# A change to a kernel

A Trainium2 kernel in raw Bass. Each change is traced through the code before it is run; then its result is given, and at the end why.

## The inputs

From the reference program:

~~~python
D_MODEL = 2048
BATCH = 1
SEQ = 512
DEPTH = 1
HEAD_DIM = 128
DN_HEADS = 6
DIL_HEADS = 4
NSA_HEADS = 6
DN_WIDTH = DN_HEADS * HEAD_DIM
DIL_WIDTH = DIL_HEADS * HEAD_DIM
NSA_WIDTH = NSA_HEADS * HEAD_DIM
MIX_WIDTH = DN_WIDTH + DIL_WIDTH + NSA_WIDTH
DN_CONV = 4
DN_CHUNK = 64
DT_MIN = 1e-3
DT_MAX = 1e-1
DIL_PATTERNS = ((128, 1), (512, 4), (2048, 16))
NSA_KV_GROUPS = 2
NSA_Q_PER_KV = NSA_HEADS // NSA_KV_GROUPS
CMP_LEN = 32
CMP_STRIDE = 16
CMP_HIDDEN = 256
SLC_BLOCK = 64
SLC_TOPK = 16
SLC_LOCAL = 2
SLC_Q_BLOCK = 32
WIN = 512
NSA_KV_COLS = 3 * 2 * NSA_KV_GROUPS * HEAD_DIM
NSA_GATE_COLS = 3 * NSA_HEADS
IN_COLS = 3 * DN_WIDTH + DN_WIDTH + 2 * DN_HEADS + 3 * DIL_WIDTH + NSA_WIDTH + NSA_KV_COLS + NSA_GATE_COLS
REL_BUCKETS = 32
REL_MAX_DIST = 2048
N_BIAS_HEADS = DIL_HEADS + NSA_HEADS
D_FF = 5632
FFN_CONV = 3
Q_BLOCK = 128
EPS = 1e-6
NEG = -1e30
kernel_name = 'hybrid_deltanet_dilated_nsa_convffn'
_drawn_inputs = setup_inputs
def setup_inputs(seed: int = 0) -> dict:
    key = jax.random.key(seed)
    ks = jax.random.split(key, 17)
    f32 = jnp.float32
    L = DEPTH
    def nrm(k, shape, scale):
        return jax.random.normal(k, shape, f32) * scale
    dt = jnp.exp(jax.random.uniform(ks[5], (L, DN_HEADS), f32, minval=math.log(DT_MIN), maxval=math.log(DT_MAX)))
    return {
        'x': nrm(ks[0], (BATCH, SEQ, D_MODEL), 1.0),
        'norm1_g': 1.0 + nrm(ks[1], (L, D_MODEL), 0.02),
        'w_in': nrm(ks[2], (L, D_MODEL, IN_COLS), D_MODEL ** -0.5),
        'dn_conv': nrm(ks[3], (L, DN_CONV, 3 * DN_WIDTH), DN_CONV ** -0.5),
        'dn_a_log': jnp.log(jax.random.uniform(ks[4], (L, DN_HEADS), f32, minval=1.0, maxval=16.0)),
        'dn_dt_bias': dt + jnp.log(-jnp.expm1(-dt)),
        'dn_norm_g': 1.0 + nrm(ks[6], (L, HEAD_DIM), 0.02),
        'cmp_pos': nrm(ks[7], (L, 2, CMP_LEN, HEAD_DIM), 0.02),
        'cmp_w1': nrm(ks[8], (L, 2, CMP_LEN * HEAD_DIM, CMP_HIDDEN), (CMP_LEN * HEAD_DIM) ** -0.5),
        'cmp_w2': nrm(ks[9], (L, 2, CMP_HIDDEN, HEAD_DIM), CMP_HIDDEN ** -0.5),
        'w_out': nrm(ks[10], (L, MIX_WIDTH, D_MODEL), MIX_WIDTH ** -0.5),
        'norm2_g': 1.0 + nrm(ks[11], (L, D_MODEL), 0.02),
        'ffn_up': nrm(ks[12], (L, D_MODEL, 2 * D_FF), D_MODEL ** -0.5),
        'ffn_conv': nrm(ks[13], (L, FFN_CONV, 2 * D_FF), FFN_CONV ** -0.5),
        'ffn_down': nrm(ks[14], (L, D_FF, D_MODEL), D_FF ** -0.5),
        'rel_bias': nrm(ks[15], (N_BIAS_HEADS, REL_BUCKETS), 0.2),
        'final_g': 1.0 + nrm(ks[16], (D_MODEL,), 0.02),
    }
def setup_inputs(seed=0):
    import zlib
    import numpy as np
    out = dict(_drawn_inputs(seed))
    spreads = {}
    factors = {'norm1_g': 4.112,
     'dn_norm_g': 7.334,
     'cmp_pos': 64.0,
     'norm2_g': 12.345,
     'final_g': 8.441,
     'rel_bias': 4.345}
    for name, (base, spread) in spreads.items():
        noise = np.random.default_rng([zlib.crc32(name.encode()), seed]).standard_normal(out[name].shape)
        drawn = base * np.exp(spread * noise) if base else spread * noise
        out[name] = jnp.asarray(drawn.astype(out[name].dtype))
    for name, factor in factors.items():
        out[name] = (out[name] * factor).astype(out[name].dtype)
    return out
~~~

## The kernel

This version passes the check below. Parts that the changes do not touch are left out, as marked.

~~~python
import math
from contextlib import ExitStack, contextmanager
from itertools import islice
import numpy as np
import concourse.bass as bass
from concourse import mybir
F32 = mybir.dt.float32
F32R = mybir.dt.float32r
ALU = mybir.AluOpType
ACT = mybir.ActivationFunctionType
AX = mybir.AxisListType
P = 128
SEQ = 512
D_MODEL = 2048
HD = 128
TB = SEQ // P
KT = D_MODEL // P
DN_H, DIL_H, NSA_H, NSA_G = 6, 4, 6, 2
NSA_R = NSA_H // NSA_G
CHUNK = 128
N_CHUNK = SEQ // CHUNK
D_FF = 5632
FT = D_FF // P
GT = 4
N_GROUP = FT // GT
CMP_LEN, CMP_STRIDE, CMP_HID = 32, 16, 256
N_CMP = (SEQ - CMP_LEN) // CMP_STRIDE + 1
BUCKETS, REL_MAX = 32, 2048
EPS = 1e-6
# ... lines 30 to 32 left out
QW = 512
RING = 8
AHEAD = 4
# ... lines 36 to 45 left out
class Count:
    def __init__(self):
        self.n, self.reg, self.per = 0, None, 0
    def at(self, k=0, div=1, scale=1):
        v = scale * ((self.n + k) // div)
        return v if self.reg is None else self.reg * (scale * self.per // div) + v
    def enter(self, reg, per):
        self.reg, self.per, self.first = reg, per, self.n
# ... lines 54 to 57 left out
def repeat(engine, times, *counts):
    with engine.Fori(0, times) as i:
        for c, per, _ in counts:
            c.enter(i, per)
        yield i
    for c, per, name in counts:
        c.leave(times, name)
def bc(ap, n):
    return ap[:, :, None].to_broadcast([ap.shape[0], ap.shape[1], n])
def program(nc, t):
    with ExitStack() as ctx:
        def sem(name):
            return ctx.enter_context(nc.semaphore(name))
        def sb(c, name, shape, dt=F32):
            return c.enter_context(nc.sbuf_tensor(name, shape, dt))
        h_hi = sb(ctx, "h_hi", [P, KT, SEQ], F32R)
        h_lo = sb(ctx, "h_lo", [P, KT, SEQ], F32R)
        w_raw = sb(ctx, "w_raw", [P, 2, 4 * QW])
        w_hi = sb(ctx, "w_hi", [P, RING, QW], F32R)
        w_lo = sb(ctx, "w_lo", [P, RING, QW], F32R)
        cst = sb(ctx, "cst", [P, N_CST, P])
        eps_t = sb(ctx, "eps_t", [P, 1])
        one_t = sb(ctx, "one_t", [P, 1])
        bank = [ctx.enter_context(nc.psum_tensor(f"bank{i}", [P, QW], F32)) for i in range(8)]
        PB, W = bank[:4], bank[4:]
        ident, ones = cst[:, K_ID, :], cst[:, K_ONE, :]
        ob = [sb(ctx, f"head_out{g}", [P, SEQ]) for g in range(NSA_G)]
# ... lines 85 to 89 left out
        lo_done = sem("lo_done")
        q_used = sem("q_used")
        pe_q, act_q, dve_q, sp_u = Count(), Count(), Count(), Count()
        def load_unit(sp):
            if sp_u.n >= 2:
                sp.wait_ge(lo_done, sp_u.at(-1, scale=4))
            u = sp_u.at()
            s = sp_u.n % 2
            src = t["weights"][u, :, :] if sp_u.reg is None else t["weights"][bass.ds(u, 1), :, :]
            if sp_u.reg is not None:
                src = src.rearrange("u p n -> p (u n)")
            sp.dma_start(w_raw[:, s, :], src).then_inc(raw_in[s], 16)
            sp_u.n += 1
# ... lines 103 to 117 left out
        def split_hi(act, n=1):
            for _ in range(n):
                act.wait_ge(raw_in[(act_q.n // 4) % 2], act_q.at(8, div=8, scale=16))
                if act_q.n >= RING:
                    act.wait_ge(q_used, act_q.at(1 - RING))
                nc.scalar.activation(w_hi[:, act_q.n % RING, :], raw_quarter(act_q), ACT.Copy)\
                    .then_inc(hi_done, 1)
                act_q.n += 1
        def split_lo(dve, n=1):
            for _ in range(n):
                dve.wait_ge(hi_done, dve_q.at(1))
                s = dve_q.n % RING
                nc.vector.tensor_tensor(w_lo[:, s, :], raw_quarter(dve_q), w_hi[:, s, :].bitcast(F32),
                                        ALU.subtract).then_inc(lo_done, 1)
                dve_q.n += 1
        dve_chain, act_chain = sem("dve_chain"), sem("act_chain")
# ... lines 134 to 137 left out
        def settle(dve):
            dve.wait_ge(dve_chain, dve_c.at())
        def link(dve, ins):
            step(ins)
            settle(dve)
        def astep(ins):
            ins.then_inc(act_chain, 1)
            act_c.n += 1
        def asettle(act):
            act.wait_ge(act_chain, act_c.at())
# ... lines 148 to 160 stand in the diff
                pe_q.n += 1
        def filler(pe, units, before=None, first=0):
            steps = iter([(u, kt) for u in range(first, units) for kt in range(KT)])
            def fill(n):
# ... lines 165 to 168 left out
            return fill
        tok = sb(ctx, "tok", [P, DN_H, 5, TB])
        r_row, r_col = sb(ctx, "rms_row", [P, SEQ]), sb(ctx, "rms_col", [P, TB])
        gate = sb(ctx, "gate", [P, 3 * NSA_H, TB])
# ... lines 173 to 236 stand in the diff
            for h in heads:
                src = bass.AP(tensor=row_d, offset=h * YLEN, ap=[[0, P], [1, YLEN]])
                sp.dma_start(rows_d.ap()[h, :, :], src).then_inc(rows_in, 16)
        def load_table(sp, tab, heads, width):
# ... lines 241 to 245 left out
        ss_ps = sem("x_ss_ps")
# ... lines 247 to 250 left out
        bias_in = sem("bias_in")
        with ExitStack() as c1, nc.Block() as block:
            xt, sq = sb(c1, "x_t", [P, KT, SEQ]), sb(c1, "x_squares", [P, KT, SEQ])
            g1 = sb(c1, "n1_g", [P, KT])
            x_in = [sem(f"x_in{i}") for i in range(len(X_PIECES))]
            first_in = [sem(f"first_in{i}") for i in range(4)]
            g1_in, const_ready, xh_hi, xh_lo, sq_a, ss_v = (
                sem(n) for n in ("n1_g_in", "const_ready", "x_hi", "x_lo", "x_sq", "x_ss"))
            @block.sync
            def _(sp):
                def x_piece(i):
                    a, e = X_PIECES[i]
                    sp.dma_start(xt[:, a:e, :], t["x_t"][:, a:e, :]).then_inc(x_in[i], 16)
# ... lines 264 to 281 left out
            def _(pool):
                nc.gpsimd.memset(eps_t[:], EPS).then_inc(const_ready, 1)
                nc.gpsimd.memset(one_t[:], 1.0).then_inc(const_ready, 1)
            @block.scalar
            def _(act):
# ... lines 287 to 305 left out
            def _(dve):
# ... lines 307 to 324 left out
            def _(pe):
                for u in range(2):
                    for kt in range(KT):
                        if u == 0:
                            pe.wait_ge(xh_lo, kt + 1)
                        project(pe, u, kt)
                pe.wait_ge(const_in, 16)
                pe.wait_ge(ss_v, 3)
                for k in range(4):
                    m = nc.tensor.matmul(W[3][:], ones, sq[:, k, :], start=(k == 0), stop=(k == 3))
                m.then_inc(ss_ps, 1)
        with ExitStack() as c2, nc.Block() as block:
# ... lines 337 to 343 left out
            ssq, rms = sb(c2, "dn_ssq", [P, TB]), sb(c2, "dn_rms", [P, TB])
# ... lines 345 to 410 left out
            def small_act(act):
# ... lines 412 to 415 left out
                astep(nc.scalar.activation(eb[:], sk[:, :, 0:DN_H].rearrange("p b h -> p h b"), ACT.Exp,
                                           scale=-1.0))
                astep(nc.scalar.activation(gate[:], sk[:, :, 2 * DN_H:].rearrange("p b c -> p c b"), ACT.Exp,
                                           scale=-1.0))
# ... lines 420 to 502 left out
                        m = nc.tensor.matmul(W[1][:, c], LT[:, lv, c], B["T"][:, c], start=True, stop=True)
# ... lines 504 to 647 left out
                link(dve, nc.vector.tensor_tensor(v3(B["T"][:]), v3(B["A"][:]), c3b(K_M1), ALU.mult))
                nc.vector.tensor_tensor(v3(B["T"][:]), c3b(K_ID), v3(B["T"][:]), ALU.subtract).then_inc(t_v, 1)
# ... lines 650 to 667 left out
                        nc.vector.tensor_tensor(B["T"][:], B["T"][:], W[2][:], ALU.subtract).then_inc(t_v, 1)
# ... lines 669 to 726 left out
            def _(pool):
                with pool.Fori(0, DN_H) as h:
                    dn_pool(pool, h)
            @block.tensor
            def _(pe):
                fill = filler(pe, 4, first=2)
                fill(4)
                small_pe(pe)
                bias_pe(pe)
                fill(4)
                rms_turn_pe(pe)
                small_turn_pe(pe)
                fill(10)
                cumulate_pe(pe)
                fill(1000)
                with repeat(pe, DN_H - 1, (pe_q, 16, "dn_pe quarters")) as h:
                    dn_pe(pe, h, 4)
                dn_pe(pe, DN_H - 1, 3)
            @block.scalar
            def _(act):
                rms_act(act)
                split_hi(act, 4)
                act.wait_ge(in_small, 32)
                nc.scalar.activation(sw_hi[:], sw[:], ACT.Copy).then_inc(sm_hi, 1)
                small_act(act)
                split_hi(act, 2)
                silu_part(act, 0)
                with repeat(act, DN_H - 1, (act_q, 16, "dn_act quarters"), (act_c, TICKS["dn_act"], "dn_act")) as h:
                    dn_act(act, h, 16, False)
                dn_act(act, DN_H - 1, 12, True)
            @block.vector
            def _(dve):
                rms_dve(dve)
                split_lo(dve, 4)
                dve.wait_ge(sm_hi, 1)
                nc.vector.tensor_tensor(sw_lo[:], sw[:], sw_hi[:].bitcast(F32), ALU.subtract).then_inc(sm_lo, 1)
                bias_dve(dve)
                small_dve(dve)
                dve.wait_ge(par_in, 32)
                split_lo(dve, 2)
                nc.vector.memset(S[:], 0.0).then_inc(o_v, 1)
                for _ in conv_steps(dve, 0):
                    pass
                with repeat(dve, DN_H - 1, (dve_q, 16, "dn_dve quarters"), (dve_c, TICKS["dn_dve"], "dn_dve")) as h:
                    dn_dve(dve, h, 16, False)
                dn_dve(dve, DN_H - 1, 12, True)
# ... lines 773 to 785 left out
        def attend_pe(pe, n, k, q, v, lg, PT, out, start, stop, fill, fills, after=None):
# ... lines 787 to 898 left out
            def _(sp):
                load_table(sp, tab, range(DIL_H), TW_DIL)
                for n in range(DIL_H):
                    load_units(sp, (Q3 + 12 * (n + 1) + AHEAD + 3) // 4)
                    sp.wait_ge(ob_v, n + 1)
                    sp.dma_start(mix_d[DN_H + n, :, :], ob[0][:]).then_inc(stored, 16)
            @block.tensor
            def _(pe):
                with repeat(pe, DIL_H // 2, (pe_q, 24, "dil_pe quarters")) as i:
                    dil_pe(pe, 2 * i)
                    dil_pe(pe, 2 * i + 1)
            @block.scalar
            def _(act):
                with repeat(act, DIL_H // 2, (act_q, 24, "dil_act quarters")) as i:
                    dil_act(act, 2 * i)
                    dil_act(act, 2 * i + 1)
            @block.vector
            def _(dve):
                with repeat(dve, DIL_H // 2, (dve_q, 24, "dil_dve quarters"), (dve_c, TICKS["dil_dve"], "dil_dve")) as i:
                    dil_dve(dve, 2 * i, 2 * i)
                    dil_dve(dve, 2 * i + 1, 2 * i + 1)
# ... lines 920 to 941 left out
        with ExitStack() as c4, nc.Block() as block:
# ... lines 943 to 1008 left out
            def nsa_act(act, r, last):
# ... lines 1010 to 1014 left out
                for g in range(NSA_G):
                    for b in range(TB):
                        act.wait_ge(c_m, 2 * r + g + 1)
                        ins = nc.scalar.activation(lc[:, g, b, :], lc[:, g, b, :], ACT.Exp, bias=nmc[:, g, b:b + 1],
                                                   accum_out=denc[:, g, b:b + 1])
# ... lines 1020 to 1043 left out
            def nsa_dve(dve, r, last):
# ... lines 1045 to 1049 left out
                def bias_of(g):
                    hd = NSA_R * g + r
                    def bias(a, e, s=1):
# ... lines 1053 to 1056 left out
                for g in range(NSA_G):
                    dve.wait_ge(c_s, 2 * r + g + 1)
                    for b in range(TB):
                        a = TW_DIL - P - P * b + CMP_LEN - 1
                        ins = nc.vector.tensor_tensor(lc[:, g, b, :], W[g][:, b * N_CMP:(b + 1) * N_CMP],
# ... lines 1062 to 1091 left out
            def _(sp):
# ... lines 1093 to 1110 left out
            def _(pe):
# ... lines 1112 to 1170 left out
            def _(act):
# ... lines 1172 to 1192 left out
            def _(dve):
                dve.wait_ge(par4, 32)
                def take_v(i):
                    dve.wait_ge(kv_tr, i + 1)
                    nc.vector.tensor_tensor(vt[i // 2][i % 2][:], W[i][:].rearrange("p (b n) -> p b n", b=TB),
                                            bc(r_col[:], P), ALU.mult).then_inc(kv_vt, 1)
                def blocks(i):
                    for g in range(NSA_G):
                        for a in range(2):
                            src = lg[:, 2 * i + g, CMP_STRIDE * a:CMP_STRIDE * (a + N_CMP)]\
                                .rearrange("p (c l) -> p c l", l=CMP_STRIDE)
                            dst = cb[:, CMP_STRIDE * a:CMP_STRIDE * (a + 1), g * N_CMP:(g + 1) * N_CMP]\
                                .rearrange("p l c -> p c l")
                            pp = pos[:, i, None, CMP_STRIDE * a:CMP_STRIDE * (a + 1)].to_broadcast([P, N_CMP, CMP_STRIDE])
                            ins = nc.vector.tensor_tensor(dst, src, pp, ALU.add)
# ... lines 1208 to 1211 left out
                def blocks_lo(i):
                    dve.wait_ge(cb_a, i + 1)
                    nc.vector.tensor_tensor(cb_lo[i], cb, cb_hi[i].bitcast(F32), ALU.subtract).then_inc(cb_l, 1)
                    dve.wait_ge(cb_l, i + 1)
                for u in range(UNITS):
                    if u in K_UNITS:
                        dve.wait_ge(q_used, Q4 - 12 + 4 * (u + 1))
                        nc.vector.tensor_tensor(KV_DST[u], PB[u % 4][:], r_row[:], ALU.mult).then_inc(kx_ev, 1)
# ... lines 1220 to 1245 left out
                dve.wait_ge(table_in, 16 * (DIL_H + NSA_H))
                take_q(dve, 0)
                with repeat(dve, NSA_R - 1, (dve_q, 8, "nsa_dve quarters"), (dve_c, TICKS["nsa_dve"], "nsa_dve")) as r:
                    nsa_dve(dve, r, False)
# ... lines 1250 to 1357 stand in the diff
                        s = pe_q.n % RING
# ... lines 1359 to 1390 stand in the diff
                        src = fw[:, v, k, g4:g4 + GT] if isinstance(g, int) else \
                            fw[:, v, k, bass.ds(g4, GT)]
                        ins = nc.vector.tensor_copy(fwg[:, v, k, :], src)
                        if v == 1 and k == 2:
                            ins.then_inc(taps_v, 1)
                        else:
                            step(ins)
                dve.wait_ge(taps_v, g + 1)
# ... lines 1399 to 1452 stand in the diff
                    split_hi(act, DNQ)
# ... lines 1454 to 1506 stand in the diff
    nf = np.maximum(n, 1).astype(np.float32)
    large = exact + (np.log(nf / np.float32(exact)) / np.float32(math.log(REL_MAX / exact))
                     * np.float32(BUCKETS - exact)).astype(np.int32)
    return np.where(n < exact, n, np.minimum(large, BUCKETS - 1))
# ... lines 1511 to 1525 left out
def bias_columns():
# ... lines 1527 to 1530 left out
    ok = (d >= 0) & (count > 0)
# ... lines 1532 to 1534 left out
def stream(w_in, cmp_w1, w_out, ffn_up, ffn_down):
    units = []
    def columns(w, c):
        units.append(w[:, c:c + P].reshape(KT, P, P).transpose(1, 0, 2).reshape(P, -1))
    def rows(w, r, c):
        units.append(w[r:r + 4 * P, c:c + QW].reshape(4, P, QW).transpose(1, 0, 2).reshape(P, -1))
    dn_w, dil_w = DN_H * HD, DIL_H * HD
    dil0 = 4 * dn_w + 2 * DN_H
    q0 = dil0 + 3 * dil_w
# ... lines 1544 to 1556 left out
    for i in range(2):
        w = cmp_w1[i].reshape(CMP_LEN, P, CMP_HID)
        for l in range(0, CMP_LEN, 8):
            units.append(w[l:l + 8].transpose(1, 0, 2).reshape(P, -1))
# ... lines 1561 to 1569 stand in the diff
                columns(ffn_up, v * D_FF + (g * GT + j) * P)
    def down(g):
        for c in range(0, D_MODEL, QW):
# ... lines 1573 to 1579 left out
def kernel(x, norm1_g, w_in, dn_conv, dn_a_log, dn_dt_bias, dn_norm_g, cmp_pos, cmp_w1, cmp_w2,
# ... lines 1581 to 1583 left out
    x, w = np.asarray(x)[0], np.asarray(w_in)[0]
    small = np.concatenate([w[:, 4 * DN_H * HD:4 * DN_H * HD + 2 * DN_H], w[:, -3 * NSA_H:]], axis=1)
    extra = np.zeros((2, DIL_H + NSA_H), np.float32)
# ... lines 1587 to 1601 stand in the diff
        "cmp_w2": np.asarray(cmp_w2)[0].reshape(2, 2, P, HD).transpose(2, 0, 1, 3),
        "ffn_conv": np.asarray(ffn_conv)[0].reshape(3, 2, FT, P).transpose(3, 1, 0, 2),
        "bias_lhs": np.concatenate([np.asarray(rel_bias).T, extra]),
        "cst": constant_tiles(),
        "onehot": bias_columns(),
    }
    arrays = {k: np.ascontiguousarray(a) for k, a in arrays.items()}
# ... lines 1609 to 1615 stand in the diff
~~~

## The check

Each version is built for the chip and then run in the instruction-level simulator with its race detector on. The run must end, and the outputs must be finite and agree with the reference within bounds. A version can fail by a data race, a semaphore race, a deadlock, NaN or inf, wrong values, a read of memory that it has not written, or a refusal by the build. The simulator fills memory that was never written with NaN and refuses most reads of bytes that still belong to an earlier tile. The race detector takes semaphore waits and drains, with what follows from them, as order. Queue order serves between TensorE's matmuls and transposes, except in the row-tile case below; on another engine it does not order a compute instruction's write after an earlier compute instruction's read, whatever the distance. It also counts as data races, when nothing orders them, two engines on one PSUM bank and 32-partition quadrant, reads included; two matmuls from different row tiles of one tiling mode into one bank and quadrant; and two Pool instructions in which different Q7 cores both read or both write the same 16 partitions, the cores being counted from each operand's start partition. A wait on an engine's compute instruction covers its earlier compute instructions. Most reads of SBUF or PSUM bytes last written under another tensor's name are refused, padding included.

## Change 1, to the kernel above

~~~diff
--- before.py
+++ after.py
@@ -148,13 +148,14 @@
         def alink(act, ins):
             astep(ins)
             asettle(act)
-        def project(pe, pb, kt):
+        def project(pe, pb, kt, tiles=None):
             s = pe_q.n % RING
             if kt % 4 == 0:
                 pe.wait_ge(lo_done, pe_q.at(1))
             k = slice(kt % 4 * P, (kt % 4 + 1) * P)
-            for n, (a, b) in enumerate(((w_hi, h_hi), (w_lo, h_hi), (w_hi, h_lo))):
-                m = nc.tensor.matmul(PB[pb][:], a[:, s, k], b[:, kt, :],
+            hi, lo = (h_hi[:, kt, :], h_lo[:, kt, :]) if tiles is None else tiles[kt]
+            for n, (a, b) in enumerate(((w_hi, hi), (w_lo, hi), (w_hi, lo))):
+                m = nc.tensor.matmul(PB[pb][:], a[:, s, k], b,
                                      start=(kt == 0 and n == 0), stop=(kt == KT - 1 and n == 2))
             if kt % 4 == 3:
                 m.then_inc(q_used, 1)
@@ -173,64 +174,6 @@
         in_small = sem("in_small")
         const_in, table_in = sem("const_in"), sem("table_in")
         stored, rows_in = sem("stored"), sem("rows_in")
-        def normalize(name, x_ready, g_row, g_in, xs, c1, ident, done=0, rest=None):
-            sq, y = sb(c1, f"{name}_sq", [P, D_MODEL]), sb(c1, f"{name}_y", [P, 2, D_MODEL])
-            ss, rs = sb(c1, f"{name}_ss", [P, TB]), sb(c1, f"{name}_rs", [P, TB])
-            sums, root, y_v, turned, hi, lo = (sem(f"{name}_{k}") for k in ("sums", "root", "y", "turned", "hi", "lo"))
-            parts = [(b, kg) for b in range(TB) for kg in range(KT // 4)]
-            def h_part(h, i):
-                b, kg = parts[i]
-                return h[:, 4 * kg:4 * kg + 4, b * P:(b + 1) * P]
-            def psum_part(i):
-                return PB[i % 4][:].rearrange("p (k n) -> p k n", k=4)
-            def act_part(act):
-                def root_of(b):
-                    x_ready(act, b)
-                    if b:
-                        act.wait_ge(sums, b)
-                    nc.scalar.activation(sq[:, done:], xs[:, b, done:], ACT.Square, accum_out=ss[:, b:b + 1])\
-                        .then_inc(sums, 1)
-                    act.wait_ge(sums, b + 1)
-                    nc.scalar.activation(rs[:, b:b + 1], ss[:, b:b + 1], ACT.Sqrt,
-                                         bias=eps_t[:] if rest is None else rest[:, b:b + 1],
-                                         scale=1.0 / D_MODEL).then_inc(root, 1)
-                root_of(0)
-                root_of(1)
-                for i, (b, kg) in enumerate(parts):
-                    act.wait_ge(turned, i + 1)
-                    nc.scalar.activation(h_part(h_hi, i), psum_part(i), ACT.Copy).then_inc(hi, 1)
-                    if kg == 3 and b + 2 < TB:
-                        root_of(b + 2)
-            def dve_part(dve):
-                def scaled(b):
-                    dve.wait_ge(root, b + 1)
-                    link(dve, nc.vector.reciprocal(rs[:, b:b + 1], rs[:, b:b + 1]))
-                    if b >= 2:
-                        dve.wait_ge(turned, 4 * (b - 1))
-                    for kg in range(KT // 4):
-                        c = slice(kg * QW, (kg + 1) * QW)
-                        nc.vector.scalar_tensor_tensor(y[:, b % 2, c], xs[:, b, c], rs[:, b:b + 1], g_row[:, c],
-                                                       ALU.mult, ALU.mult).then_inc(y_v, 1)
-                dve.wait_ge(g_in, 16)
-                scaled(0)
-                scaled(1)
-                for i, (b, kg) in enumerate(parts):
-                    if kg == 0 and 1 <= b < TB - 1:
-                        scaled(b + 1)
-                    dve.wait_ge(hi, i + 1)
-                    nc.vector.tensor_tensor(h_part(h_lo, i), psum_part(i), h_part(h_hi, i).bitcast(F32), ALU.subtract)\
-                        .then_inc(lo, 1)
-            def pe_part(pe):
-                for i, (b, kg) in enumerate(parts):
-                    pe.wait_ge(y_v, i + 1)
-                    if i >= 4:
-                        pe.wait_ge(lo, i - 3)
-                    for k in range(4):
-                        kt = 4 * kg + k
-                        m = nc.tensor.transpose(PB[i % 4][:, k * P:(k + 1) * P], y[:, b % 2, kt * P:(kt + 1) * P],
-                                                ident)
-                    m.then_inc(turned, 1)
-            return act_part, dve_part, pe_part, y_v, lo
         STORED2 = 16
         def spread_bias(sp, heads):
             sp.wait_ge(stored, STORED2)
@@ -1250,108 +1193,106 @@
                 nsa_dve(dve, NSA_R - 1, True)
         CG = D_MODEL // QW
         c5 = ctx.enter_context(ExitStack())
-        xs = sb(c5, "xs", [P, TB, D_MODEL])
-        xr_in, bank_free, wo_ps = (sem(n) for n in ("xr_in", "bank_free", "wo_ps"))
+        x1 = sb(c5, "x1_t", [P, KT, SEQ])
+        H2A = 10
+        h2_hi, h2_lo = sb(c5, "h2_hi", [P, H2A, SEQ], F32R), sb(c5, "h2_lo", [P, H2A, SEQ], F32R)
+        h2 = [(h2_hi[:, d, :], h2_lo[:, d, :]) for d in range(H2A)] +             [(h_hi[:, i, :], h_lo[:, i, :]) for i in range(KT - H2A)]
+        g2, fg = sb(c5, "n2_g", [P, KT]), sb(c5, "fin_g", [P, KT])
+        ssq, sq = ob
+        xr_in, g2_in, wo_free, h2_a, h2_v, sq_a, ss_v = (
+            sem(n) for n in ("xr_in", "n2_g_in", "wo_free", "h2_a", "h2_v", "x1_sq", "x1_ss"))
         Q5 = Q_HEAD + 8 * (NSA_R - 1)
-        N2_DONE = D_MODEL - QW
-        rest = sb(c5, "n2_rest", [P, TB])
-        rest_a = sem("n2_rest_a")
-        g2_row, g2_in = sb(c5, "gain_row", [P, D_MODEL]), sem("n2_g_in")
-        with ExitStack() as c6, nc.Block() as block:
-            sq5 = sb(c6, "wo_squares", [P, N2_DONE])
+        def h2_high(act, d):
+            nc.scalar.activation(h2[d][0], x1[:, d, :], ACT.Copy, scale=g2[:, d:d + 1]).then_inc(h2_a, 1)
+        def h2_low(dve, d):
+            dve.wait_ge(h2_a, d + 1)
+            nc.vector.scalar_tensor_tensor(h2[d][1], x1[:, d, :], g2[:, d:d + 1], h2[d][0].bitcast(F32),
+                                           ALU.mult, ALU.subtract).then_inc(h2_v, 1)
+        def square(act, d):
+            act.wait_ge(ss_v, d + 1)
+            nc.scalar.activation(sq[:], x1[:, d, :], ACT.Square).then_inc(sq_a, 1)
+        def add_square(dve, d):
+            dve.wait_ge(sq_a, d + 1)
+            dve.wait_ge(ss_v, d + 1)
+            nc.vector.tensor_tensor(ssq[:], ssq[:], sq[:], ALU.add).then_inc(ss_v, 1)
+        def residual(dve, d):
+            dve.wait_ge(q_used, Q5 + 4 * (d + 1))
+            nc.vector.tensor_tensor(x1[:, d, :], x1[:, d, :], PB[d % 4][:], ALU.add).then_inc(wo_free, 1)
+            dve.wait_ge(wo_free, 4 + d + 1)
+        with nc.Block() as block:
             @block.sync
             def _(sp):
                 sp.wait_ge(stored, 16 * KT + STORED2)
                 for kt in MIX_LATE:
                     load_mix(sp, [kt], m_in[2])
                 load_unit(sp)
-                sp.dma_start(xs[:], t["x"].rearrange("(b p) d -> p b d", p=P)).then_inc(xr_in, 16)
-                load_unit(sp)
-                sp.dma_start(g2_row[:], t["g2"]).then_inc(g2_in, 16)
+                for c in range(CG):
+                    sp.dma_start(x1[:, 4 * c:4 * c + 4, :], t["x_t"][:, 4 * c:4 * c + 4, :]).then_inc(xr_in, 16)
+                sp.dma_start(g2[:], t["g2"]).then_inc(g2_in, 16)
+                sp.dma_start(fg[:], t["final_g"]).then_inc(g2_in, 16)
                 load_units(sp, (Q5 + 16 * CG + AHEAD + 3) // 4)
             @block.tensor
             def _(pe):
-                with repeat(pe, CG // 2, (pe_q, 32, "wo_pe quarters")) as i:
-                    for c in range(2):
+                with repeat(pe, CG, (pe_q, 16, "wo_pe quarters")) as i:
+                    for j in range(4):
+                        pe.wait_ge(wo_free, 4 * i + j + 1)
                         for kt in range(KT):
-                            s = pe_q.n % RING
-                            pe.wait_ge(lo_done, pe_q.at(1))
                             pe.wait_ge(m_lo, len(MIX_EARLY) if kt < MIX_LATE[0] else KT)
-                            for b in range(TB):
-                                if kt == 0:
-                                    pe.wait_ge(bank_free, 8 * i + 4 * c + b + 1)
-                                for n, (x, w) in enumerate(((h_hi, w_hi), (h_lo, w_hi), (h_hi, w_lo))):
-                                    m = nc.tensor.matmul(bank[4 * c + b][:], x[:, kt, b * P:(b + 1) * P], w[:, s, :],
-                                                         start=(kt == 0 and n == 0), stop=(kt == KT - 1 and n == 2))
-                                if kt == KT - 1 and b < TB - 1:
-                                    m.then_inc(wo_ps, 1)
-                            m.then_inc(q_used, 1)
-                            pe_q.n += 1
+                            project(pe, j, kt)
             @block.scalar
             def _(act):
                 for i in range(len(MIX_EARLY), KT):
                     mix_hi(act, i)
-                with repeat(act, CG // 2, (act_q, 32, "wo_act quarters")) as i:
-                    split_hi(act, 32)
-                act.wait_ge(bank_free, 8 + 4 * (CG - 1))
-                for b in range(TB):
-                    if b:
-                        act.wait_ge(rest_a, b)
-                    nc.scalar.activation(sq5[:], xs[:, b, 0:N2_DONE], ACT.Square, accum_out=rest[:, b:b + 1])\
-                        .then_inc(rest_a, 1)
+                act.wait_ge(g2_in, 32)
+                for d in range(KT):
+                    split_hi(act, 4)
+                    if d < KT - 1:
+                        act.wait_ge(wo_free, 4 + d + 1)
+                        if d < H2A:
+                            h2_high(act, d)
+                        square(act, d)
             @block.vector
             def _(dve):
-                dve.sem_inc(bank_free, 8)
+                dve.sem_inc(wo_free, 4)
                 for i in range(len(MIX_EARLY), KT):
                     mix_lo(dve, i)
-                with repeat(dve, CG // 2, (dve_q, 32, "wo_dve quarters")) as i:
-                    for c in range(2):
-                        split_lo(dve, KT)
-                        dve.wait_ge(xr_in, 16)
-                        for b in range(TB):
-                            if b < TB - 1:
-                                dve.wait_ge(wo_ps, 6 * i + 3 * c + b + 1)
-                            else:
-                                dve.wait_ge(q_used, Q5 + 32 * i + 16 * (c + 1))
-                            dst = xs[:, b, bass.ds(i * 2 * QW + c * QW, QW)]
-                            nc.vector.tensor_tensor(dst, dst, bank[4 * c + b][:], ALU.add).then_inc(bank_free, 1)
-                dve.wait_ge(rest_a, TB)
-                link(dve, nc.vector.tensor_scalar(rest[:], rest[:], 1.0 / D_MODEL, EPS, ALU.mult, ALU.add))
-                dve.wait_ge(bank_free, 8 + 4 * CG)
-        with ExitStack() as c6, nc.Block() as block:
-            n2_act, n2_dve, n2_pe, _, _ = normalize("n2", lambda e, b: None, g2_row, g2_in, xs, c6, ident, N2_DONE, rest)
-            @block.scalar
-            def _(act):
-                n2_act(act)
-            @block.vector
-            def _(dve):
-                n2_dve(dve)
-            @block.tensor
-            def _(pe):
-                n2_pe(pe)
+                dve.wait_ge(stored, 16 * KT + STORED2)
+                nc.vector.memset(ssq[:], 0.0).then_inc(ss_v, 1)
+                dve.wait_ge(xr_in, 64)
+                dve.wait_ge(g2_in, 32)
+                for d in range(KT):
+                    split_lo(dve, 4)
+                    if d < KT - 1:
+                        residual(dve, d)
+                        if d < H2A:
+                            h2_low(dve, d)
+                        add_square(dve, d)
         Q7 = Q5 + 16 * CG
         GQ = 8 * GT + 4 * CG
         with ExitStack() as c7, nc.Block() as block:
-            g_hi = sb(c7, "g_hi", [P, 2, GT, SEQ], F32R)
-            g_lo = sb(c7, "g_lo", [P, 2, GT, SEQ], F32R)
-            cg, cv, gf = (sb(c7, f"ffn_{n}", [P, SEQ]) for n in ("gate", "val", "prod"))
+            g_hi, g_lo = (h[:].rearrange("p (s j) n -> p s j n", s=4)[:, 2:4] for h in (h_hi, h_lo))
+            cg, cv = ob[0][:], ob[1][:]
+            gf, *us = (sb(c7, f"ffn_{n}", [P, SEQ])[:] for n in ("prod", "up_gate", "up_val"))
+            r2 = r_row
             fw = sb(c7, "ffn_w", [P, 2, 3, FT])
             fwg = sb(c7, "ffn_wg", [P, 2, 3, GT])
-            fwd = sb(c7, "ffn_wd", [P, 2, 3, GT])
-            fg, squares = g2_row, sb(c7, "fin_squares", [P, QW])
-            ss, rs = sb(c7, "fin_ss", [P, TB, CG]), sb(c7, "fin_rs", [P, TB])
-            (par7, up_free, tap_a, silu7, prod_v, gh_a, gl_v, dn_free, dn_ps, taps_v) = (
-                sem(f"ffn_{n}") for n in "par up_free tap silu prod g_hi g_lo down_free down_ps taps".split())
-            (fin_sq, fin_g, fin_sum, fin_rms, fin_rs, fin_a, fin_v, out_s) = (
-                sem(f"fin_{n}") for n in "squares gain sum rms rs act dve out".split())
-            FIN_A = D_MODEL // 2
-            def up_pe(pe, g, slot):
+            (par7, up_free, conv_v7, tap_a, silu7, prod_v, gh_a, gl_v, dn_free, dn_ps, taps_v, r2_ps, r2_root, r2_ok) = (
+                sem(f"ffn_{n}") for n in ("par up_free conv tap silu prod g_hi g_lo down_free down_ps taps r2_ps "
+                                          "r2_root r2_ok").split())
+            (fin_sq, fin_ss, fin_ps, fin_root, fin_ok, fin_v, out_s) = (
+                sem(f"fin_{n}") for n in "squares sum ps root ok scaled out".split())
+            def up_pe(pe, g, slot, first=False):
                 for j in range(GT):
                     for v in range(2):
                         bk = 2 * (j % 2) + v
                         pe.wait_ge(up_free, 8 * g + 2 * j + v + 1)
                         for kt in range(KT):
-                            project(pe, bk, kt)
+                            if first and j == 0 and v == 0:
+                                pe.wait_ge(h2_v, kt + 1)
+                            project(pe, bk, kt, h2)
+                        if first and j == 0 and v == 0:
+                            pe.wait_ge(ss_v, KT + 1)
+                            nc.tensor.matmul(W[0][:], ones, ssq[:], start=True, stop=True).then_inc(r2_ps, 1)
             def down_pe(pe, g, slot):
                 for c in range(CG):
                     for kt in range(GT):
@@ -1359,32 +1300,35 @@
                         pe.wait_ge(lo_done, pe_q.at(1))
                         if c == 0:
                             pe.wait_ge(gl_v, 4 * g + kt + 1)
-                        for b in range(TB):
+                        for b in range(4):
                             if kt == 0:
                                 pe.wait_ge(dn_free, 16 * g + 4 * c + b + 1)
-                            for n, (x, w) in enumerate(((g_hi, w_hi), (g_lo, w_hi), (g_hi, w_lo))):
-                                m = nc.tensor.matmul(W[b][:], x[:, slot, kt, b * P:(b + 1) * P], w[:, s, :],
+                            for n, (w, x) in enumerate(((w_hi, g_hi), (w_lo, g_hi), (w_hi, g_lo))):
+                                m = nc.tensor.matmul(W[b][:], w[:, s, b * P:(b + 1) * P], x[:, slot, kt, :],
                                                      start=(kt == 0 and n == 0), stop=(kt == GT - 1 and n == 2))
-                            if kt == GT - 1 and b < TB - 1:
+                            if kt == GT - 1 and b < 3:
                                 m.then_inc(dn_ps, 1)
                         m.then_inc(q_used, 1)
                         pe_q.n += 1
-            def up_act(act, g, slot, q_start):
+            def up_act(act, g, slot, q_start, first=False):
                 for j in range(GT):
                     split_hi(act, 8)
                     for v, dst in ((0, cg), (1, cv)):
-                        act.wait_ge(q_used, q_start + 8 * j + 4 * v + 4)
+                        if first and j == 0 and v == 0:
+                            act.wait_ge(r2_ps, 1)
+                            nc.scalar.activation(r2[:], W[0][:], ACT.Sqrt, bias=eps_t[:], scale=1.0 / D_MODEL)\
+                                .then_inc(r2_root, 1)
+                        act.wait_ge(up_free, 4 + 8 * g + 2 * j + v + 1)
                         if v == 0 and j == 0:
                             act.wait_ge(taps_v, g + 1)
                         if v == 0:
                             act.wait_ge(prod_v, 4 * g + j)
-                        nc.scalar.activation(dst[:], PB[2 * (j % 2) + v][:], ACT.Copy, scale=fwg[:, v, 2, j:j + 1])\
-                            .then_inc(tap_a, 1)
-                    act.wait_ge(up_free, 4 + 8 * g + 2 * j + 1)
-                    nc.scalar.activation(cg[:], cg[:], ACT.Silu).then_inc(silu7, 1)
+                        nc.scalar.activation(dst, us[v], ACT.Copy, scale=fwg[:, v, 2, j:j + 1]).then_inc(tap_a, 1)
+                    act.wait_ge(conv_v7, 8 * g + 2 * j + 1)
+                    nc.scalar.activation(cg, cg, ACT.Silu).then_inc(silu7, 1)
                     act.wait_ge(prod_v, 4 * g + j + 1)
-                    nc.scalar.activation(g_hi[:, slot, j, :], gf[:], ACT.Copy).then_inc(gh_a, 1)
-            def up_dve(dve, g, slot):
+                    nc.scalar.activation(g_hi[:, slot, j, :], gf, ACT.Copy).then_inc(gh_a, 1)
+            def up_dve(dve, g, slot, q_start, first=False):
                 g4 = g * GT
                 for v in range(2):
                     for k in range(3):
@@ -1399,54 +1343,75 @@
                 for j in range(GT):
                     split_lo(dve, 8)
                     for v, dst in ((0, cg), (1, cv)):
+                        if first and j == 0 and v == 0:
+                            dve.wait_ge(r2_root, 1)
+                            nc.vector.reciprocal(r2[:], r2[:]).then_inc(r2_ok, 1)
+                            dve.wait_ge(r2_ok, 1)
+                        dve.wait_ge(q_used, q_start + 8 * j + 4 * v + 4)
+                        nc.vector.tensor_tensor(us[v], PB[2 * (j % 2) + v][:], r2[:], ALU.mult).then_inc(up_free, 1)
+                        dve.wait_ge(up_free, 4 + 8 * g + 2 * j + v + 1)
                         dve.wait_ge(tap_a, 8 * g + 2 * j + v + 1)
-                        bk = PB[2 * (j % 2) + v]
-                        link(dve, nc.vector.scalar_tensor_tensor(dst[:, 1:SEQ], bk[:, 0:SEQ - 1], fwg[:, v, 1, j:j + 1],
+                        link(dve, nc.vector.scalar_tensor_tensor(dst[:, 1:SEQ], us[v][:, 0:SEQ - 1], fwg[:, v, 1, j:j + 1],
                                                                  dst[:, 1:SEQ], ALU.mult, ALU.add))
-                        nc.vector.scalar_tensor_tensor(dst[:, 2:SEQ], bk[:, 0:SEQ - 2], fwg[:, v, 0, j:j + 1],
-                                                       dst[:, 2:SEQ], ALU.mult, ALU.add).then_inc(up_free, 1)
-                        dve.wait_ge(up_free, 4 + 8 * g + 2 * j + v + 1)
+                        nc.vector.scalar_tensor_tensor(dst[:, 2:SEQ], us[v][:, 0:SEQ - 2], fwg[:, v, 0, j:j + 1],
+                                                       dst[:, 2:SEQ], ALU.mult, ALU.add).then_inc(conv_v7, 1)
+                        dve.wait_ge(conv_v7, 8 * g + 2 * j + v + 1)
                     dve.wait_ge(silu7, 4 * g + j + 1)
                     dve.wait_ge(gl_v, 4 * g + j)
-                    nc.vector.tensor_tensor(gf[:], cg[:], cv[:], ALU.mult).then_inc(prod_v, 1)
+                    nc.vector.tensor_tensor(gf, cg, cv, ALU.mult).then_inc(prod_v, 1)
                     dve.wait_ge(gh_a, 4 * g + j + 1)
-                    nc.vector.tensor_tensor(g_lo[:, slot, j, :], gf[:], g_hi[:, slot, j, :].bitcast(F32), ALU.subtract)\
+                    nc.vector.tensor_tensor(g_lo[:, slot, j, :], gf, g_hi[:, slot, j, :].bitcast(F32), ALU.subtract)\
                         .then_inc(gl_v, 1)
-            def down_dve(dve, g, q_start, splits=4 * CG):
+            def down_dve(dve, g, q_start, last=False):
                 for c in range(CG):
-                    split_lo(dve, max(0, min(4, splits - 4 * c)))
-                    for b in range(TB):
-                        if b < TB - 1:
+                    if not (last and c == CG - 1):
+                        split_lo(dve, 4)
+                    for b in range(4):
+                        if b < 3:
                             dve.wait_ge(dn_ps, 12 * g + 3 * c + b + 1)
                         else:
                             dve.wait_ge(q_used, q_start + 4 * (c + 1))
                         dve.wait_ge(dn_free, 4 + 16 * g + 4 * c + b)
-                        dst = xs[:, b, c * QW:(c + 1) * QW]
+                        dst = x1[:, 4 * c + b, :]
                         nc.vector.tensor_tensor(dst, dst, W[b][:], ALU.add).then_inc(dn_free, 1)
+                        if last and (c or b):
+                            square_sum(dve, 4 * c + b - 1)
+            def square_sum(dve, d):
+                dve.wait_ge(fin_sq, d + 1)
+                if d:
+                    dve.wait_ge(fin_ss, d)
+                    nc.vector.tensor_tensor(ssq[:], ssq[:], sq[:], ALU.add).then_inc(fin_ss, 1)
+                else:
+                    nc.vector.tensor_copy(ssq[:], sq[:]).then_inc(fin_ss, 1)
             @block.sync
             def _(sp):
                 sp.dma_start(fw[:], t["ffn_conv"]).then_inc(par7, 16)
-                sp.dma_start(fg[:], t["final_g"]).then_inc(par7, 16)
                 load_units(sp, (Q7 + GQ * N_GROUP) // 4)
-                for b in range(TB):
-                    sp.wait_ge(fin_a, b + 1)
-                    sp.wait_ge(fin_v, 2 * (b + 1))
-                    sp.dma_start(t["out"][b * P:(b + 1) * P, :], xs[:, b, :]).then_inc(out_s, 16)
-                sp.wait_ge(out_s, 16 * TB)
+                for d in range(0, KT, 2):
+                    sp.wait_ge(fin_v, d + 2)
+                    sp.dma_start(t["out"][:, d:d + 2, :], x1[:, d:d + 2, :]).then_inc(out_s, 16)
+                sp.wait_ge(out_s, 16 * (KT // 2))
             @block.tensor
             def _(pe):
-                up_pe(pe, 0, 0)
+                up_pe(pe, 0, 0, True)
                 with repeat(pe, N_GROUP // 2, (pe_q, 2 * GQ, "ffn_pe quarters")) as i:
                     up_pe(pe, 2 * i + 1, 1)
                     down_pe(pe, 2 * i, 0)
                     up_pe(pe, 2 * i + 2, 0)
                     down_pe(pe, 2 * i + 1, 1)
                 down_pe(pe, N_GROUP - 1, 0)
+                pe.wait_ge(fin_ss, KT)
+                pe.wait_ge(dn_free, 4 + 16 * N_GROUP)
+                nc.tensor.matmul(W[0][:], ones, ssq[:], start=True, stop=True).then_inc(fin_ps, 1)
             UPQ, DNQ = 8 * GT, 4 * CG
             @block.scalar
             def _(act):
-                act.wait_ge(par7, 32)
-                up_act(act, 0, 0, Q7)
+                act.wait_ge(wo_free, 4 + KT)
+                for d in range(H2A, KT):
+                    h2_high(act, d)
+                square(act, KT - 1)
+                act.wait_ge(par7, 16)
+                up_act(act, 0, 0, Q7, True)
                 with repeat(act, N_GROUP // 2, (act_q, 2 * GQ, "ffn_act quarters")) as i:
                     q0 = Q7 + UPQ + 2 * GQ * i
                     up_act(act, 2 * i + 1, 1, q0)
@@ -1454,53 +1419,39 @@
                     up_act(act, 2 * i + 2, 0, q0 + GQ)
                     split_hi(act, DNQ)
                 split_hi(act, DNQ - AHEAD)
-                for c in range(CG):
-                    for b in range(TB):
-                        act.wait_ge(dn_free, 4 + 16 * (N_GROUP - 1) + 4 * c + b + 1)
-                        if c or b:
-                            act.wait_ge(fin_sq, 4 * c + b)
-                        nc.scalar.activation(squares[:], xs[:, b, c * QW:(c + 1) * QW], ACT.Square,
-                                             accum_out=ss[:, b, c:c + 1]).then_inc(fin_sq, 1)
-                act.wait_ge(fin_sum, 1)
-                nc.scalar.activation(rs[:], rs[:], ACT.Sqrt, bias=eps_t[:], scale=1.0 / D_MODEL).then_inc(fin_rms, 1)
-                act.wait_ge(fin_rs, 1)
-                act.wait_ge(fin_g, TB * (CG - 1))
-                for b in range(TB):
-                    nc.scalar.activation(xs[:, b, 0:FIN_A], xs[:, b, 0:FIN_A], ACT.Copy, scale=rs[:, b:b + 1])\
-                        .then_inc(fin_a, 1)
-            @block.gpsimd
-            def _(pool):
-                pool.wait_ge(par7, 32)
-                for c in range(CG - 1):
-                    for b in range(TB):
-                        pool.wait_ge(fin_sq, 4 * c + b + 1)
-                        cc = slice(c * QW, (c + 1) * QW)
-                        nc.gpsimd.tensor_tensor(xs[:, b, cc], xs[:, b, cc], fg[:, cc], ALU.mult).then_inc(fin_g, 1)
+                for d in range(KT):
+                    act.wait_ge(dn_free, 4 + 16 * (N_GROUP - 1) + d + 1)
+                    if d:
+                        act.wait_ge(fin_ss, d)
+                    nc.scalar.activation(sq[:], x1[:, d, :], ACT.Square).then_inc(fin_sq, 1)
+                act.wait_ge(fin_ps, 1)
+                nc.scalar.activation(r2[:], W[0][:], ACT.Sqrt, bias=eps_t[:], scale=1.0 / D_MODEL).then_inc(fin_root, 1)
             @block.vector
             def _(dve):
-                dve.sem_inc(up_free, 4)
+                dve.sem_inc(up_free, 3)
                 dve.sem_inc(dn_free, 4)
-                dve.wait_ge(par7, 32)
-                up_dve(dve, 0, 0)
+                residual(dve, KT - 1)
+                dve.sem_inc(up_free, 1)
+                for d in range(H2A, KT):
+                    h2_low(dve, d)
+                add_square(dve, KT - 1)
+                dve.wait_ge(par7, 16)
+                up_dve(dve, 0, 0, Q7, True)
                 with repeat(dve, N_GROUP // 2, (dve_q, 2 * GQ, "ffn_dve quarters"),
                             (dve_c, TICKS["ffn_dve"], "ffn_dve")) as i:
                     q0 = Q7 + UPQ + 2 * GQ * i
-                    up_dve(dve, 2 * i + 1, 1)
+                    up_dve(dve, 2 * i + 1, 1, q0)
                     down_dve(dve, 2 * i, q0 + UPQ)
-                    up_dve(dve, 2 * i + 2, 0)
+                    up_dve(dve, 2 * i + 2, 0, q0 + GQ)
                     down_dve(dve, 2 * i + 1, q0 + GQ + UPQ)
-                down_dve(dve, N_GROUP - 1, Q7 + GQ * N_GROUP - DNQ, DNQ - AHEAD)
-                dve.wait_ge(fin_sq, TB * CG)
-                nc.vector.tensor_reduce(rs[:], ss[:], AX.X, ALU.add).then_inc(fin_sum, 1)
-                dve.wait_ge(fin_rms, 1)
-                nc.vector.reciprocal(rs[:], rs[:]).then_inc(fin_rs, 1)
-                dve.wait_ge(fin_rs, 1)
-                dve.wait_ge(fin_g, TB * (CG - 1))
-                for b in range(TB):
-                    c2, c3 = slice(FIN_A, D_MODEL - QW), slice(D_MODEL - QW, D_MODEL)
-                    nc.vector.tensor_scalar(xs[:, b, c2], xs[:, b, c2], rs[:, b:b + 1], None, ALU.mult).then_inc(fin_v, 1)
-                    nc.vector.scalar_tensor_tensor(xs[:, b, c3], xs[:, b, c3], rs[:, b:b + 1], fg[:, c3],
-                                                   ALU.mult, ALU.mult).then_inc(fin_v, 1)
+                down_dve(dve, N_GROUP - 1, Q7 + GQ * N_GROUP - DNQ, True)
+                square_sum(dve, KT - 1)
+                dve.wait_ge(fin_root, 1)
+                nc.vector.reciprocal(r2[:], r2[:]).then_inc(fin_ok, 1)
+                dve.wait_ge(fin_ok, 1)
+                for d in range(KT):
+                    nc.vector.scalar_tensor_tensor(x1[:, d, :], x1[:, d, :], fg[:, d:d + 1], r2[:], ALU.mult, ALU.mult)\
+                        .then_inc(fin_v, 1)
 def rel_bucket(dist):
     exact = BUCKETS // 2
     n = np.maximum(dist, 0)
@@ -1561,9 +1512,8 @@
     for r in range(NSA_R):
         for g in range(NSA_G):
             columns(w_in, q0 + (g * NSA_R + r) * HD)
-    for c in range(0, D_MODEL, QW):
-        for r in range(0, D_MODEL, 4 * P):
-            rows(w_out, r, c)
+    for d in range(KT):
+        columns(w_out, d * P)
     def up(g):
         for j in range(GT):
             for v in range(2):
@@ -1587,15 +1537,14 @@
     extra[0, :DIL_H] = 1
     extra[1, DIL_H:] = 1
     arrays = {
-        "x": x,
         "x_t": x.T.reshape(KT, P, SEQ).transpose(1, 0, 2),
         "weights": stream(w, np.asarray(cmp_w1)[0], np.asarray(w_out)[0], np.asarray(ffn_up)[0],
                           np.asarray(ffn_down)[0]),
         "w_small": small.reshape(KT, P, N_SMALL).transpose(1, 0, 2),
         "ab": np.broadcast_to(np.stack([np.asarray(dn_a_log)[0], np.asarray(dn_dt_bias)[0]])[None], (P, 2, DN_H)),
         "g1": np.asarray(norm1_g).reshape(KT, P).T,
-        "g2": np.broadcast_to(np.asarray(norm2_g), (P, D_MODEL)),
-        "final_g": np.broadcast_to(np.asarray(final_g)[None], (P, D_MODEL)),
+        "g2": np.asarray(norm2_g).reshape(KT, P).T,
+        "final_g": np.asarray(final_g).reshape(KT, P).T,
         "dn_conv": np.asarray(dn_conv)[0].reshape(4, 3, DN_H, P).transpose(3, 2, 1, 0),
         "dn_norm": np.asarray(dn_norm_g)[0].reshape(P, 1),
         "cmp_pos": np.asarray(cmp_pos)[0].transpose(2, 0, 1),
@@ -1609,7 +1558,7 @@
     nc = bacc.Bacc("TRN2", target_bir_lowering=False, num_devices=1)
     t = {k: nc.dram_tensor(f"in_{k}", a.shape, mybir.dt.from_np(a.dtype), kind="ExternalInput").ap()
          for k, a in arrays.items()}
-    t["out"] = nc.dram_tensor("out", (SEQ, D_MODEL), F32, kind="ExternalOutput").ap()
+    t["out"] = nc.dram_tensor("out", (P, KT, SEQ), F32, kind="ExternalOutput").ap()
     program(nc, t)
     r = run_bass_kernel_spmd(nc, [{f"in_{k}": a for k, a in arrays.items()}], core_ids=[0])
-    return r.results[0]["out"].reshape(1, SEQ, D_MODEL)
+    return r.results[0]["out"].transpose(2, 1, 0).reshape(1, SEQ, D_MODEL)
~~~

### Trace

1. Hunks in order.
 - `project` gains `tiles`.
 - `normalize` is removed.
 - c5: `xs` becomes `x1` (transposed), with `h2_hi`/`h2_lo` (10 tiles), `g2`, `fg`, and `ssq, sq = ob`. The w_out product now goes through `project` into PB, with `residual`, `h2_high`/`h2_low` and `square`/`add_square`.
 - FFN buffers: `g_hi`/`g_lo` become views of `h_hi`/`h_lo`, `cg, cv` are `ob`, `us` is new, and `r2 = r_row`.
 - `up_pe`, `up_act`, `up_dve`: an `r2` chain through W[0], and DVE evacuates PB into `us`.
 - `down_pe`/`down_dve`: operands swapped, and `square_sum` is added in the last group.
 - Tails: final norm by a ones matmul, output in transposed layout.
 - Host: w_out streamed by columns, gains as [P, KT], `x` dropped, output transposed back.

2. Space. The new c5+c7 tensors are `x1` 32 KiB, `h2` 40 KiB, three rows of 6 KiB, and about 1.3 KiB of small ones: about 79.3 KiB. The old set was `xs` 32, `gain_row` 8, `g_hi`/`g_lo` 32, three rows 6, squares 2, and small ones: over 81 KiB. The new peak is lower, so this closes.

3. Weight layout. `columns(w_out, d * P)` gives 16 units of four quarters, 64 = 16*CG quarters, the same count as the old 4x4 `rows`. `project` takes slice `kt % 4 * P` of quarter `kt // 4`, matching the `(KT, P, P)` transposition. In `down_pe`, quarter kt holds 128 rows and 512 columns; block b yields output columns 512c+128b, which is `x1[:, 4 * c + b, :]`. Shapes agree.

4. w_out loop. PE waits `wo_free` at 4i+j+1. For d=0 that is 1 of the initial 4. For d=7 it is 8 = 4 + residuals 0..3, so PB[3] is free. For d=15 it is 16 = 4+12. ACT at d=0 splits Q5+4..Q5+7, the last needing `q_used` at Q5. At d=15 it needs Q5+60, unit 14 finished. DVE splits first, then waits Q5+4(d+1). No cycle here.

5. Does `sq` or `ssq` race with stores of `ob`? DVE waits `stored` at 16*KT+STORED2 before the memset. ACT's first `square` waits `ss_v` 1, which follows it. `square(d)` needs d+1, so the previous add has finished. `add_square` waits `sq_a` d+1 and its own `ss_v` d+1. The total is 17 = `KT + 1`, which PE waits for. Closed by those waits.

6. Are `h2` tiles overwritten by `g_hi`? `h2` entries 10..15 are h_hi tiles 0..5, while the view `[:, 2:4]` of s=4 is tiles 8..15. Disjoint. Tiles 0..5 are written after ACT waits `wo_free` 20, which follows `q_used` Q5+64, so the mix reads by PE have ended. `h2_v` reaches 10 in the first block and 16 in the second; PE's waits for kt+1 are met.

7. PB[3] is still held by d=15 at FFN entry. DVE gives `up_free` 3, runs `residual(dve, KT - 1)` with its wait, then gives 1 more. Bank 3 needs `up_free` 4 at j=1, v=1, so it is protected.

8. The r2 chain: PE's matmul into W[0] follows `ss_v` 17. ACT's Sqrt waits `r2_ps`, the reciprocal waits `r2_root`, and `us` follows `r2_ok`. ACT's preceding `split_hi(act, 8)` needs at most `q_used` Q7+4, which the first projection supplies without r2. `cg` overwrites `ssq` only after `up_free` 5, later than that matmul's read. ACT and DVE are the only PSUM readers, each ordered against PE.

9. Up loop, j=2, v=0, g=0: PE needs `up_free` 5, that is, `us` of index 0 written. DVE rewrites `us[0]` after waiting `tap_a` and `conv_v7` of the previous j. Silu waits `conv_v7` 8g+2j+1. The slot rewrite of `g_hi` follows `up_free`, which follows `q_used` of a later up projection than the earlier down. Links per `up_dve` remain 5 steps plus 8 links, so TICKS stays consistent.

10. The last down group now has a two-way exchange. Let S = Q7 + GQ*N_GROUP − DNQ = Q7+512. ACT holds a lead of AHEAD=4: at Q7+4 it runs `up_act` (32) and then five bodies of 96, arriving at Q7+516 = S+4. It then runs `split_hi(act, DNQ - AHEAD)`, twelve quarters S+4..S+15, and only afterwards enters the loop that increments `fin_sq`.

11. What does that split need? `act.wait_ge(q_used, act_q.at(1 - RING))` is n−7. Quarter S+7 needs S, quarter S+11 needs S+4, quarter S+12 needs S+5, and quarter S+15 needs S+8. Thus ACT cannot reach its squares until PE has finished quarters of c=1.

12. What does PE need for c=1? At kt=0: `pe.wait_ge(dn_free, 16 * g + 4 * c + b + 1)`, with g=10: 165, 166, 167, 168 for b=0..3. Before this group `dn_free` is 4+160 = 164. Values 167 and 168 therefore need the adds for d=2 and d=3. Quarter S+4 increments `q_used` to S+5 only after b=3.

13. What does DVE do? At c=0 it runs `split_lo(dve, 4)` for S+4..S+7; ACT can supply these, since it needs at most S. It adds d=0 (`dn_free` 165), then d=1 (166). Now `if last and (c or b)` is true, so `square_sum(dve, 0)` executes `dve.wait_ge(fin_sq, 1)`.

14. Can `fin_sq` reach 1? Its only increment is ACT's Square, after the twelve splits. PE completes c=0, so `q_used` is S+4, and passes b=0 and b=1 of c=1, then stops at `dn_free` 167. ACT stops before quarter S+12, wanting S+5. DVE stops wanting `fin_sq` 1. DVE waits on ACT, ACT on PE, PE on DVE: a closed cycle on every schedule.

15. Could another increment release it? `q_used` comes from PE alone here and `dn_free` from DVE alone. The old `down_dve` had no `fin_sq` wait, so the adds flowed while ACT was still splitting; the wait is new. A different ring phase does not help: quarter S+15, which the stream's end requires, needs S+8 under `RING = 8`.

16. Remaining tail, briefly: the final matmul waits `fin_ss` 16 and `dn_free` 180, DVE scales with `fg` and `r2` after `fin_ok`, and SP stores pairs after `fin_v` d+2. These are consistent but never reached.

17. Weighing: no race or unwritten read was found earlier, and the stages before the last down group proceed. The cycle of steps 11 to 14 is independent of timing and stops the run. The forecast is a deadlock in the last down group.

Verdict before the run: it deadlocks (chance of passing: 3 in 100).

### Result

The version deadlocked.

~~~text
DeadlockException: Deadlock detected!
simulate(): machine quiescent with 42 timeline(s) still parked — deadlock:
  core 0 I-10436: parked on SemWait { wait: SyncWait { sync_type: semaphore, id: 104, ant_name: Some("q_used"), wait_mode: sem_ge_imm, wait_value: Some(829), wait_reg: None }, receive_overhead_ns: 8 }
  core 0 I-11667: parked on SemWait { wait: SyncWait { sync_type: semaphore, id: 245, ant_name: Some("fin_squares"), wait_mode: sem_ge_imm, wait_value: Some(1), wait_reg: None }, receive_overhead_ns: 7 }
  core 0 I-11803: parked on SemWait { wait: SyncWait { sync_type: semaphore, id: 96, ant_name: Some("barrier_Pool_Activation_PE_DVE_SP_gather"), wait_mode: sem_ge_imm, wait_value: Some(4), wait_reg: None }, receive_overhead_ns: 8 }
  core 0 I-7274: parked on SemWait { wait: SyncWait { sync_type: semaphore, id: 250, ant_name: Some("fin_scaled"), wait_mode: sem_ge_imm, wait_value: Some(2), wait_reg: None }, receive_overhead_ns: 0 }
  core 0 I-9439: parked on SemWait { wait: SyncWait { sync_type: semaphore, id: 239, ant_name: Some("ffn_down_free"), wait_mode: sem_ge_imm, wait_value: Some(167), wait_reg: None }, receive_overhead_ns: 29 }
[cut]
~~~

## Trying a fix

Steps 10 to 14 found this cycle. ACT is parked on `q_used` 829, DVE on `fin_squares` 1, PE on `ffn_down_free` 167; with S = 824 these are S+5, the first square and the free of W[2]. The sums must start after DVE's last split, at `c = 2`.

~~~diff
--- before.py
+++ after.py
@@ -1375,6 +1375,7 @@
                         dst = x1[:, 4 * c + b, :]
                         nc.vector.tensor_tensor(dst, dst, W[b][:], ALU.add).then_inc(dn_free, 1)
-                        if last and (c or b):
-                            square_sum(dve, 4 * c + b - 1)
+                        if last and c >= CG // 2:
+                            for d in range(2):
+                                square_sum(dve, 8 * (c - CG // 2) + 2 * b + d)
             def square_sum(dve, d):
                 dve.wait_ge(fin_sq, d + 1)
@@ -1446,5 +1447,4 @@
                     down_dve(dve, 2 * i + 1, q0 + GQ + UPQ)
                 down_dve(dve, N_GROUP - 1, Q7 + GQ * N_GROUP - DNQ, True)
-                square_sum(dve, KT - 1)
                 dve.wait_ge(fin_root, 1)
                 nc.vector.reciprocal(r2[:], r2[:]).then_inc(fin_ok, 1)
~~~

At `c = 2` DVE has split quarter S+15, so ACT has finished its splits and each square waits only on DVE. Two sums per add cover d = 0 to 15 once. The newest add at c, b is 4c+b; the highest sum is 8(c-2)+2b+1, never above it, and equal only at 15. `fin_ss` still ends at 16. The remaining risk is a fault in the unreached final tail or an unreported race; on reading, none shows. Chance of passing: 88 in 100.

The patched version passed the check.

The pass confirms that the cycle is gone and that the tail runs clean; no chip ran it. The patch cures the fault and gives up only the interleaving of sums with the adds of `c = 0` and `c = 1`. "The sums must start after DVE's last split" is too strong: ACT's `split_hi(act, DNQ - AHEAD)` could instead be cut into fours between its squares. The removed tail call was not tested alone.

## Why change 1 failed

The deciding rule is in the code: each of the three waits is met only by an increment that stands behind another of them. The order of `split_hi` before ACT's squares also stood in the passing kernel; there `down_dve` had no `fin_sq` wait, so its adds kept flowing. A chip would hang too: the Trainium skill's page on debugging hangs names an unsatisfiable set of semaphore waits as a cause (not run).

The trace in hindsight. Steps 10 to 14 decided it, and they hold. Recounted: 4 + 32 + 5·96 = 516, so ACT starts at S+4; `dn_free` stands at 4 + 160 + 2 = 166 when DVE stops, the 4 being the initial `sem_inc` and the other 162 the adds. Step 9's remark that TICKS stays consistent rests on a table left out; its count of 5 steps and 8 links is right. The patched version passed with the rest of the change intact, which settles in the simulator the doubts of steps 4 to 9 and the tail that step 16 only skimmed.

To carry over. When a change makes an evacuating engine wait on another engine's per-tile result, check that the other engine does not first have to run a ring-limited batch that needs those same evacuations; compare the batch's furthest `q_used` demand with where the matmul stream stops.
